# A change to a kernel

A Trainium2 kernel in raw Bass. Each change is traced through the code before it is run; then its result is given, and at the end why.

## The inputs

From the reference program:

~~~python
D_MODEL = 1024
BATCH = 1
SEQ = 1024
DEPTH = 2
CTX_LEN = 256
GRID_W = 64
NORM_EPS = 1e-6
MLSTM_WIDTH = 512
MLSTM_HEADS = 4
MLSTM_HEAD_DIM = MLSTM_WIDTH // MLSTM_HEADS
MLSTM_CHUNK = 64
RWKV_WIDTH = 512
RWKV_HEAD_DIM = 64
RWKV_HEADS = RWKV_WIDTH // RWKV_HEAD_DIM
RWKV_DECAY_LORA = 64
RWKV_ICLR_LORA = 64
RWKV_LN_EPS = 64e-5
HGRN_WIDTH = 512
HGRN_HEADS = 4
HGRN_CHUNK = 32
HYENA_WIDTH = 512
HYENA_BANDS = 16
HYENA_POS_DIM = 1 + 2 * HYENA_BANDS
HYENA_FILTER_HIDDEN = 64
HYENA_SIN_FREQ = 1.0
HYENA_FAST_DECAY = 0.3
HYENA_SLOW_DECAY = 1.5
HYENA_TARGET = 1e-2
HYENA_MOD_SHIFT = 0.05
EVEN_SPLITS = (MLSTM_WIDTH,) * 5 + (4 * MLSTM_HEADS,) + (RWKV_WIDTH,) * 4 + (2 * RWKV_DECAY_LORA, 2 * RWKV_ICLR_LORA)
EVEN_IN = sum(EVEN_SPLITS)
ODD_SPLITS = (HGRN_WIDTH,) * 5 + (HYENA_WIDTH,) * 4
ODD_IN = sum(ODD_SPLITS)
MIX_WIDTH_EVEN = MLSTM_WIDTH + RWKV_WIDTH
MIX_WIDTH_ODD = HGRN_WIDTH + HYENA_WIDTH
kernel_name = 'hybrid_mlstm_rwkv7_hgrn2_hyena_dit'
~~~

The reference program's inputs, by name, type and shape:

~~~text
x: float32 [1, 1024, 1024]
c: float32 [1, 1024]
ctx: float32 [1, 256, 1024]
c_ctx: float32 [1024]
l0_norm_g: float32 [1024]
l0_mod_w: float32 [1024, 3072]
l0_mod_b: float32 [3072]
l0_w_in: float32 [1024, 4880]
l0_w_out: float32 [1024, 1024]
l0_mlstm_conv_w: float32 [3, 1024]
l0_mlstm_gate_b: float32 [16]
l0_mlstm_norm_g: float32 [512]
l0_rwkv_mu: float32 [3, 512]
l0_rwkv_w0: float32 [2, 512]
l0_rwkv_w_up: float32 [2, 64, 512]
l0_rwkv_a0: float32 [2, 512]
l0_rwkv_a_up: float32 [2, 64, 512]
l0_rwkv_k_k: float32 [512]
l0_rwkv_k_a: float32 [512]
l0_rwkv_r_k: float32 [8, 64]
l0_rwkv_ln_w: float32 [512]
l0_rwkv_ln_b: float32 [512]
hgrn_lower_bounds: float32 [2, 512]
l1_norm_g: float32 [1024]
l1_mod_w: float32 [1024, 3072]
l1_mod_b: float32 [3072]
l1_w_in: float32 [1024, 4608]
l1_w_out: float32 [1024, 1024]
l1_hgrn_norm_g: float32 [512]
l1_hyena_short_w: float32 [3, 1536]
l1_hyena_short_b: float32 [1536]
l1_hyena_w1: float32 [33, 64]
l1_hyena_b1: float32 [64]
l1_hyena_w2: float32 [64, 64]
l1_hyena_b2: float32 [64]
l1_hyena_w3: float32 [64, 1024]
l1_hyena_bias: float32 [512]
final_norm_g: float32 [1024]
~~~

## The kernel

This version passes the check below. Parts that the changes do not touch are left out, as marked.

~~~python
from contextlib import ExitStack
import numpy as np
import concourse.bass as bass
from concourse import mybir
F32 = mybir.dt.float32
U32 = mybir.dt.uint32
ALU = mybir.AluOpType
ACT = mybir.ActivationFunctionType
AX = mybir.AxisListType
P = 128
D = 1024
KT = D // P
CTX, LAT = 256, 1024
TOK = CTX + LAT
TILES = TOK // P
CTX_TILES = CTX // P
W = 512
WT = W // P
# ... lines 19 to 24 left out
R_HEADS, R_DIM, R_CHUNK = 8, 64, 64
# ... lines 26 to 57 left out
class Program:
# ... lines 59 to 68 left out
        self.psum = ctx.enter_context(nc.psum_tensor("psum", [P, 8, BANK], F32))
        self.consts = self.keep("consts", [P, N_CONSTS])
        self.params = self.keep("params", [P, N_PARAMS])
    def keep(self, name, shape, dtype=F32):
        return self.ctx.enter_context(self.nc.sbuf_tensor(name, shape, dtype))
# ... lines 74 to 86 left out
    def const(self, name, rows=P):
        at, width = CONSTS[name]
        return self.consts[0:rows, at:at + width]
    def param(self, name, i, rows=P):
        at = PARAMS[name][0] + i
        return self.params[0:rows, at:at + 1]
# ... lines 93 to 97 left out
        def _(sp):
            for dst, of in copies:
                sp.dma_start(dst, of).then_inc(copied, 16)
            sp.wait_ge(copied, 16 * len(copies))
def stage_modulated_norm(p, layer, x, gate_dram, hT):
# ... lines 103 to 116 left out
    squares_ready = p.semaphore("norm_squares_ready")
# ... lines 118 to 127 left out
    with ExitStack() as local:
# ... lines 129 to 138 left out
        with nc.Block() as block:
# ... lines 140 to 183 left out
            def _(act):
                nc.scalar.activation(
                    silu[:, :, :], p.params[:, at_c:at_c + 16].rearrange("p (r k) -> p k r", r=2), ACT.Silu).then_inc(silu_ready, 1)
                for i in range(TILES):
                    act.wait_ge(x_loaded[i % SLOTS], 16 * (i // SLOTS + 1))
                    if i:
                        act.wait_ge(squares_ready, i)
                    nc.scalar.activation(junk[:, :], xt[:, i % SLOTS, :], ACT.Square,
                                         accum_out=stat[:, i, 0:1]).then_inc(squares_ready, 1)
                    act.wait_ge(mean_ready, i + 1)
                    nc.scalar.activation(stat[:, i, 2:3], stat[:, i, 1:2], ACT.Sqrt).then_inc(root_ready, 1)
# ... lines 195 to 206 left out
            def _(dve):
                def norm(i):
                    dve.wait_ge(squares_ready, i + 1)
# ... lines 210 to 248 left out
def stage_project(p, name, hT, w_dram, jobs, finish={}, silu={}, store={}, loads=(), norm=None):
# ... lines 250 to 258 left out
    roots_ready = p.semaphore("project_roots_ready")
# ... lines 260 to 285 left out
    with ExitStack() as local:
        weight = local.enter_context(nc.sbuf_tensor(f"project_weight_{name}", [P, SLOTS, KT, W], F32))
        if norm is not None:
            assert not finish
            squares = local.enter_context(nc.sbuf_tensor(f"project_squares_{name}", [P, 2, W], F32))
            stat = local.enter_context(nc.sbuf_tensor(f"project_stat_{name}", [P, 4, TILES, WT], F32))
            by_head = lambda a: a.rearrange("p (h n) -> p h n", h=WT)
        with nc.Block() as block:
            @block.sync
            def _(sp):
                for b, (col, width, *_) in enumerate(jobs):
                    if b >= SLOTS:
                        sp.wait_ge(products_ready, ends[b - SLOTS])
                    src = (p.dram[col].rearrange("(k p) n -> p k n", p=P) if isinstance(col, str)
                           else w_view[:, :, col:col + width])
                    sp.dma_start(weight[:, b % SLOTS, :, 0:width], src).then_inc(weight_loaded[b % SLOTS], 16)
# ... lines 302 to 316 left out
            def _(act):
                if norm is not None:
                    act.wait_ge(means_ready, 1)
                    nc.scalar.activation(stat[:, 2], stat[:, 1], ACT.Sqrt).then_inc(roots_ready, 1)
# ... lines 321 to 341 left out
            def _(dve):
# ... lines 343 to 347 left out
                if norm is not None:
# ... lines 349 to 352 left out
                    dve.wait_ge(roots_ready, 1)
                    then(nc.vector.reciprocal(stat[:, 3], stat[:, 2]))
                    for t in range(TILES):
                        wide = stat[:, 3, t, :].unsqueeze(2).broadcast_to([P, WT, P])
                        nc.vector.tensor_tensor(by_head(norm[:, t, :]), by_head(norm[:, t, :]), wide, ALU.mult).then_inc(normed, 1)
# ... lines 358 to 364 left out
            def _(pool):
                for dst, of in loads:
                    nc.gpsimd.dma_start(dst, of).then_inc(side_loaded, 16)
                if norm is not None:
                    for b in range(2):
                        for t in range(TILES):
# ... lines 371 to 375 left out
                            nc.gpsimd.tensor_tensor(norm[:, t, :], norm[:, t, :], jobs[b][3][:, t, :], ALU.mult).then_inc(gated, 1)
# ... lines 377 to 389 left out
    before, here, after = taps
# ... lines 391 to 398 left out
def stage_gate_rows(p, gate_i, gate_f, rows, carry):
# ... lines 400 to 407 left out
    with ExitStack() as local:
# ... lines 409 to 415 left out
        with nc.Block() as block:
# ... lines 417 to 430 left out
            def _(dve):
# ... lines 432 to 440 left out
                nc.vector.tensor_scalar(gate_f[:, :], gate_f[:, :], p.param("gate_b_f", 0, R), None, ALU.add).then_inc(biased, 1)
# ... lines 442 to 472 left out
def stage_gate_columns(p, rows, carry, sel, cols, carry_wide):
# ... lines 474 to 479 left out
    with nc.Block() as block:
        @block.tensor
        def _(pe):
            for n, name in enumerate(kinds):
                for c in range(TILES):
                    last = nc.tensor.transpose(p.psum[:, n, c * R:(c + 1) * R], rows[name][:, c * P:(c + 1) * P],
                                               p.const("ident")[0:R, 0:R])
                last.then_inc(turned, 1)
            for r in range(2 * M_HEADS):
                last = nc.tensor.matmul(p.psum[:, 4, r * TILES:(r + 1) * TILES], sel[0:R, r * P:(r + 1) * P],
                                        carry[:, :], start=True, stop=True)
            last.then_inc(turned, 1)
        @block.vector
        def _(dve):
            for n in range(4):
                dve.wait_ge(turned, n + 1)
                nc.vector.tensor_copy(cols[:, n], p.psum[:, n, 0:TILES * R].rearrange("p (c r) -> p c r", r=R)).then_inc(copied, 1)
            dve.wait_ge(turned, 5)
            nc.vector.tensor_copy(carry_wide[:, :, :],
                                              p.psum[:, 4, 0:8 * TILES].rearrange("p (r c) -> p r c", c=TILES)).then_inc(copied, 1)
def stage_turn(p, kT, k_tok):
# ... lines 501 to 504 left out
    with nc.Block() as block:
        @block.tensor
        def _(pe):
            for i in range(TILES):
                if i >= 8:
                    pe.wait_ge(copied, i - 7)
                for h in range(WT):
                    last = nc.tensor.transpose(p.psum[:, i % 8, h * P:(h + 1) * P], kT[:, h, i * P:(i + 1) * P],
                                               p.const("ident"))
                last.then_inc(turned, 1)
        @block.scalar
        def _(act):
            for i in range(TILES):
                act.wait_ge(turned, i + 1)
                nc.scalar.copy(k_tok[:, i, :, :], p.psum[:, i % 8, :].rearrange("p (h n) -> p h n", h=WT)).then_inc(copied, 1)
# ... lines 520 to 523 left out
def stage_mlstm_scan(p, qT, kT, k_tok, v_aug, rows, cols, carry_wide, sel, caps, y):
    nc = p.nc
    H, C = M_HEADS, M_CHUNK
# ... lines 527 to 538 left out
    with ExitStack() as local:
# ... lines 540 to 544 left out
        keys = sb("keys", [P, 2, H, P])
        num = sb("num", [P, 2, H, P + 1])
        den = sb("den", [P, 2, 3, H])
        with nc.Block() as block:
            @block.tensor
            def _(pe):
# ... lines 551 to 562 left out
                for i, (d, c) in enumerate(steps):
# ... lines 564 to 588 left out
                    for h in range(H):
                        last = nc.tensor.matmul(p.psum[:, update[0] + h // 2, (h % 2) * (P + 1):(h % 2 + 1) * (P + 1)],
                                                keys[:, i % 2, h, :], v_aug[:, c, h, :], start=True, stop=True)
                    last.then_inc(sig["update_ready"], 1)
            @block.scalar
            def _(act):
                for i, (d, c) in enumerate(steps):
                    act.wait_ge(sig["capped"], H * (i + 1))
                    if i >= 2:
                        act.wait_ge(sig["inside_ready"], i - 1)
                    nc.scalar.activation(weight[:, i % 2], capped[:, i % 2], ACT.Exp).then_inc(sig["weights_exp"], 1)
            @block.gpsimd
            def _(pool):
                for i, (d, c) in enumerate(steps):
                    if i >= 2:
                        pool.wait_ge(sig["update_ready"], i - 1)
                    nc.gpsimd.tensor_tensor(
                        keys[:, i % 2], k_tok[:, c], col(3, c, d).unsqueeze(2).broadcast_to([P, H, P]), ALU.mult).then_inc(sig["keys_scaled"], 1)
# ... lines 607 to 662 left out
def stage_heads_rmsnorm(p, y, gate, gate_dram, tiles, heads_eps):
    nc = p.nc
    H = WT
    p.begin_stage()
    squares = p.semaphore("hn_squares")
    sums = p.semaphore("hn_sums")
    roots = p.semaphore("hn_roots")
    done = p.semaphore("hn_done")
    gate_loaded = p.semaphore("hn_gate_loaded")
    with ExitStack() as local:
        sq = local.enter_context(nc.sbuf_tensor(f"hn_squares_t{len(tiles)}", [P, 2, W], F32))
        st = local.enter_context(nc.sbuf_tensor(f"hn_stat{len(tiles)}", [P, TILES, 3, H], F32))
        with nc.Block() as block:
            @block.sync
            def _(sp):
                sp.dma_start(gate, gate_dram).then_inc(gate_loaded, 16)
            @block.scalar
            def _(act):
                for i, t in enumerate(tiles):
                    if i >= 2:
                        act.wait_ge(sums, 2 * i - 2)
                    nc.scalar.activation(sq[:, i % 2, :], y[:, t, :], ACT.Square).then_inc(squares, 1)
                for i, t in enumerate(tiles):
                    act.wait_ge(sums, 2 * i + 2)
                    nc.scalar.activation(st[:, i, 1, :], st[:, i, 1, :], ACT.Sqrt).then_inc(roots, 1)
            @block.gpsimd
            def _(pool):
                pool.wait_ge(gate_loaded, 16)
                for i, t in enumerate(tiles):
                    pool.wait_ge(squares, i + 1)
                    nc.gpsimd.tensor_tensor(y[:, t, :], y[:, t, :], gate[:, t, :], ALU.mult).then_inc(done, 1)
            @block.vector
            def _(dve):
                for i, t in enumerate(tiles):
                    dve.wait_ge(squares, i + 1)
# ... lines 698 to 700 left out
                for i, t in enumerate(tiles):
                    dve.wait_ge(roots, i + 1)
# ... lines 703 to 707 left out
def stage_turn_back(p, y, tiles, scale, shift, factor, mix, first, offset=0):
# ... lines 709 to 714 left out
    with ExitStack() as local:
        mixT = local.enter_context(nc.sbuf_tensor(f"back_mixT{first}_{len(tiles)}", [P, WT, TOK], F32))
        with nc.Block() as block:
            @block.tensor
            def _(pe):
                for i, t in enumerate(tiles):
                    if i >= 8:
                        pe.wait_ge(copied, WT * (i - 7))
                    for h in range(WT):
                        last = nc.tensor.transpose(p.psum[:, i % 8, h * P:(h + 1) * P], y[:, t, h * P:(h + 1) * P],
                                                   p.const("ident"))
                    last.then_inc(turned, 1)
            @block.scalar
            def _(act):
                for i, t in enumerate(tiles):
                    act.wait_ge(turned, i + 1)
                    for h in range(WT):
                        nc.scalar.activation(mixT[:, h, offset + t * P:offset + (t + 1) * P],
                                                         p.psum[:, i % 8, h * P:(h + 1) * P], ACT.Identity,
                                                         scale=scale(h), bias=shift(h) if shift else 0.0).then_inc(copied, 1)
            @block.gpsimd
            def _(pool):
                if factor is not None:
                    for i, t in enumerate(tiles):
                        pool.wait_ge(copied, WT * (i + 1))
                        out = mixT[:, :, t * P:(t + 1) * P]
                        nc.gpsimd.tensor_tensor(out, out, factor[:, :, t * P:(t + 1) * P], ALU.mult).then_inc(multiplied, 1)
            @block.sync
            def _(sp):
                sp.wait_ge(copied, WT * len(tiles))
                if factor is not None:
                    sp.wait_ge(multiplied, len(tiles))
                at = offset + tiles[0] * P
                sp.dma_start(mix[first:first + WT, :, at:TOK].rearrange("k p t -> p k t"), mixT[:, :, at:TOK]).then_inc(stored, 16)
                sp.wait_ge(stored, 16)
def mlstm_branch(p, free, hT, mix):
    nc = p.nc
    w_in = p.dram["l0_w_in"]
    with ExitStack() as outer:
        so = lambda name, shape: outer.enter_context(nc.sbuf_tensor(name, shape, F32))
        y = so("m_y", [P, TILES, W])
        with ExitStack() as inner:
# ... lines 757 to 764 left out
            with ExitStack() as gates:
                sg = lambda name, shape: gates.enter_context(nc.sbuf_tensor(name, shape, F32))
                gate_rows = sg("m_gates", [GATE_ROWS, 2, TOK])
                with ExitStack() as raws:
                    raw = raws.enter_context(nc.sbuf_tensor("m_raw", [P, WT, TOK], F32))
                    conv = lambda out, which: (lambda then, j: conv3(
                        nc, then, out[:, j, :], raw[:, j, :], [p.param("conv_w", 8 * tap + WT * which + j) for tap in range(3)]))
# ... lines 772 to 780 left out
                    def _(pool):
                        nc.gpsimd.memset(v_aug[:, :, :, P:P + 1], 1.0)
# ... lines 783 to 792 left out
        stage_project(p, "mo", hT, w_in, [
            (3 * W, W, ACT.Sigmoid, gate_o, True, (0, TILES)), (4 * W, W, ACT.Silu, gate_z, True, (0, TILES))], norm=y)
        stage_turn_back(p, y, range(TILES), lambda h: p.param("m_norm_g", h), None, None, mix, 0)
R_CHUNKS = TOK // R_CHUNK
R_PAIRS = R_HEADS // 2
# ... lines 798 to 805 left out
        before = (s < t) if d == 0 else (s > t)
# ... lines 807 to 816 left out
def const_spread():
    out = np.zeros((2 * TILES, TILES, P), np.float32)
    for i in range(TILES):
        for h in range(2):
            out[2 * i + h, i, R_DIM * h:R_DIM * (h + 1)] = 1
# ... lines 822 to 829 left out
        def _(dve):
            mu = p.params[:, at:at + 12]
            nc.vector.tensor_scalar(taps[:, 0, :], mu, 0.5, None, ALU.mult).then_inc(made, 1)
            nc.vector.tensor_scalar(taps[:, 1, :], mu, -1.0, 1.0, ALU.mult, ALU.add).then_inc(made, 1)
def token_shift(nc, raw, outs, taps, which):
    def finish(then, j):
        n = which * WT + j
        for i, (rows, out) in enumerate(outs):
            side, here = taps[rows, 0, n:n + 1], taps[rows, 1, n:n + 1]
            last = conv3(nc, then, out[:, j, :], raw[rows, j, :], [side, here, side])
            if i < len(outs) - 1:
                then(last)
        return last
    return finish
def lora_products(nc, p, up, down, d, j, bank):
    for n, (at, width) in enumerate(GROUPS):
# ... lines 846 to 852 stand in the diff
    lora_ready = p.semaphore("rp_lora_ready")
    lora_read = p.semaphore("rp_lora_read")
    logs_ready = p.semaphore("rp_logs_ready")
    exps_ready = p.semaphore("rp_exps_ready")
    squares_ready = p.semaphore("rp_squares_ready")
    norms_ready = p.semaphore("rp_norms_ready")
    roots_ready = p.semaphore("rp_roots_ready")
    inverse_ready = p.semaphore("rp_inverse_ready")
    inverse_turned = p.semaphore("rp_inverse_turned")
    inverse_copied = p.semaphore("rp_inverse_copied")
    inverse_spread = p.semaphore("rp_inverse_spread")
    spread_loaded = p.semaphore("rp_spread_loaded")
    raw_keys_ready = p.semaphore("rp_raw_keys_ready")
    pair_done = p.semaphore("rp_pair_done")
    r_loaded, kr_loaded = p.semaphores("rp_r_loaded", 2), p.semaphores("rp_kr_loaded", 2)
    kk_ready = p.semaphore("rp_kk_ready")
    kk_moved = p.semaphores("rp_kk_moved", 2)
    half_e = -float(np.exp(-0.5))
    with ExitStack() as local:
        sb = lambda name, shape: local.enter_context(nc.sbuf_tensor(f"rp_{name}{d}", shape, F32))
        log_w, rate, decay = sb("log_w", [P, TOK]), sb("rate", [P, TOK]), sb("decay", [P, TOK])
        kk_buffers, norm, grown = sb("kk", [P, 2, TOK]), sb("norm", [P, TOK]), sb("grown", [P, TOK])
        carry_on = sb("carry_on", [P, TOK])
        r_in, kr_in = sb("r_in", [P, 2, TOK]), sb("kr_in", [P, 2, TOK])
        if d == 0:
            norms, inverse_rows, spread = sb("norms", [P, 3, 2 * TILES]), sb("inverse_rows", [2 * TILES, P]), sb("spread", [2 * TILES, TOK])
        chunked = lambda a: a.rearrange("p (c t) -> p c t", t=R_CHUNK)
        order = slice(None) if d == 0 else slice(None, None, -1)
        first, last_of_chunk = (0, R_CHUNK - 1) if d == 0 else (R_CHUNK - 1, 0)
        with nc.Block() as block:
            @block.sync
            def _(sp):
                if d == 0:
                    sp.dma_start(spread[:, :], p.dram["const_spread"]).then_inc(spread_loaded, 16)
                for j in range(R_PAIRS):
                    if j >= 2:
                        sp.wait_ge(pair_done, j - 1)
                    sp.dma_start(r_in[:, j % 2, :], r_dram[j]).then_inc(r_loaded[j % 2], 16)
# ... lines 891 to 904 stand in the diff
                    lora_products(nc, p, up[:, 0], down[:, 0], d, j, 0)
# ... lines 906 to 916 stand in the diff
                    pe.wait_ge(spread_loaded, 16)
                    pe.wait_ge(inverse_copied, j + 1)
                    for t in range(TILES):
# ... lines 920 to 937 stand in the diff
                    for n, (at, width) in enumerate(GROUPS):
                        nc.scalar.activation(rate[:, at:at + width], p.psum[:, 3 + n, 0:width], ACT.Sigmoid,
                                             bias=p.param("r_a0", WT * d + j)).then_inc(lora_read, 1)
                    if d == 0:
                        act.wait_ge(inverse_turned, j + 1)
                        nc.scalar.copy(inverse_rows[:, :], p.psum[0:2 * TILES, 7, 0:P]).then_inc(inverse_copied, 1)
                    act.wait_ge(logs_ready, j + 1)
                    nc.scalar.activation(log_w[:, :], log_w[:, :], ACT.Exp).then_inc(exps_ready, 1)
# ... lines 946 to 951 stand in the diff
                def then(instruction):
                    made[0] += 1
                    instruction.then_inc(chain, 1)
# ... lines 955 to 969 stand in the diff
                    dve.wait_ge(lora_read, 6 * (j + 1))
                    then(nc.vector.tensor_scalar(log_w[:, :], log_w[:, :], half_e, None, ALU.mult))
                    then(nc.vector.tensor_tensor_scan(decay[:, order], carry_on[:, order], log_w[:, order], 0.0, ALU.mult, ALU.add))
                    nc.vector.tensor_tensor(log_w[:, :], decay[:, :], log_w[:, :], ALU.subtract).then_inc(logs_ready, 1)
                    if d == 0:
# ... lines 975 to 980 stand in the diff
                    dve.wait_ge(exps_ready, 3 * (j + 1))
                    for q in range(2):
                        rows = slice(R_DIM * q, R_DIM * q + R_DIM)
                        nc.vector.tensor_tensor(queries[rows, j, :, q, :], chunked(kk[rows, :]), chunked(log_w[rows, :]), ALU.mult)
                        nc.vector.tensor_tensor(queries[rows, j, :, 1 - q, :], chunked(grown[rows, :]), chunked(rT[rows, :]), ALU.mult)
                    then(nc.vector.tensor_copy(chunk_decay[:, j, :], chunked(grown[:, :])[:, :, last_of_chunk]))
                    then(nc.vector.tensor_tensor(norm[:, :], kk, rate[:, :], ALU.mult))
                    for q in range(2):
                        rows = slice(R_DIM * q, R_DIM * q + R_DIM)
                        last = nc.vector.scalar_tensor_tensor(keys[rows, j, :, q, :], chunked(norm[rows, :]), -1.0, chunked(decay[rows, :]),
                                                              ALU.mult, ALU.mult)
                    then(last)
                    then(nc.vector.tensor_scalar(rate[:, :], rate[:, :], p.param("r_k_a", j), mix_k[:, j:j + 1], ALU.mult, ALU.add))
                    then(nc.vector.tensor_tensor(rate[:, :], rate[:, :], krT, ALU.mult))
                    for q in range(2):
                        rows = slice(R_DIM * q, R_DIM * q + R_DIM)
                        last = nc.vector.tensor_tensor(keys[rows, j, :, 1 - q, :], chunked(rate[rows, :]), chunked(decay[rows, :]), ALU.mult)
                    last.then_inc(pair_done, 1)
                    dve.wait_ge(pair_done, j + 1)
def stage_rwkv_scan(p, d, queries, keys, vT, chunk_decay, y):
    nc = p.nc
    C, J = R_CHUNK, R_PAIRS
# ... lines 1003 to 1015 left out
    with ExitStack() as local:
# ... lines 1017 to 1037 left out
        with nc.Block() as block:
            @block.sync
            def _(sp):
                sp.dma_start(own[:, :], p.dram["const_rwkv"][:, d * R_MASKS:(d + 1) * R_MASKS]).then_inc(masks_loaded, 16)
            @block.tensor
            def _(pe):
                for i in range(0, N, 2):
                    def turn(lane, what, turned):
                        for j in range(J):
                            last = nc.tensor.transpose(bank(lane, 3)[:, j * P:(j + 1) * P], what(j, steps[i + lane]), p.const("ident"))
                        last.then_inc(turned, 1)
                    def between_levels(n):
                        for lane in range(2):
                            s = i + lane
                            if n == 0:
                                turn(lane, lambda j, c: keys[:, j, c, :, :].rearrange("p k t -> p (k t)"), sig["keys_turned"])
# ... lines 1054 to 1056 left out
                            elif n == 2:
                                pe.wait_ge(sig["v_copied"], s + 1)
                                turn(lane, lambda j, c: queries[:, j, c, :, :].rearrange("p k t -> p (k t)"), sig["queries_turned"])
# ... lines 1060 to 1066 left out
                    for lane in range(2):
# ... lines 1068 to 1071 left out
                        for j, q in both:
                            nc.tensor.matmul(bank(lane, q)[:, j * P:(j + 1) * P], keys[part(q), j, c, :, :],
                                             queries[part(q), j, c, :, :], start=True, stop=True)
                        for j, q in both:
                            last = nc.tensor.matmul(bank(lane, 2)[part(q), j * C:(j + 1) * C], queries[part(q), j, c, q, :],
                                                    keys[part(q), j, c, q, :], start=True, stop=True)
# ... lines 1078 to 1106 left out
                    for lane in range(2):
# ... lines 1108 to 1115 left out
                        for j, q in both:
                            nc.tensor.matmul(output(j, q), queries[part(q), j, c, 1 - q, :], state[part(q), j, :], start=(j == 0), stop=False)
# ... lines 1118 to 1161 left out
            def _(dve):
# ... lines 1163 to 1170 left out
                for i in range(0, N, 2):
# ... lines 1172 to 1195 left out
                    for lane in range(2):
# ... lines 1197 to 1203 left out
                        nc.vector.tensor_tensor(
                            state[:, :, :], state[:, :, :], chunk_decay[:, :, c].unsqueeze(2).broadcast_to([P, J, C]), ALU.mult).then_inc(sig["state_ready"], 1)
# ... lines 1206 to 1210 left out
def stage_rwkv_bonus(p, r_dram, kr_dram, vT, down, up, mix_k, bonus):
# ... lines 1212 to 1219 left out
    r_loaded, kr_loaded = p.semaphores("rp_r_loaded", 2), p.semaphores("rp_kr_loaded", 2)
    with ExitStack() as local:
# ... lines 1222 to 1224 left out
        r_in, kr_in = sb("r_in", [P, 2, TOK]), sb("kr_in", [P, 2, TOK])
        with nc.Block() as block:
            @block.sync
            def _(sp):
                for j in range(R_PAIRS):
                    if j >= 2:
                        sp.wait_ge(products_ready, j - 1)
                    sp.dma_start(r_in[:, j % 2, :], r_dram[j]).then_inc(r_loaded[j % 2], 16)
                    sp.dma_start(kr_in[:, j % 2, :], kr_dram[j]).then_inc(kr_loaded[j % 2], 16)
            @block.tensor
            def _(pe):
                for j in range(R_PAIRS):
# ... lines 1237 to 1240 left out
                    lora_products(nc, p, up[:, 1], down[:, 1], 0, j, 0)
                    lora_products(nc, p, up[:, 1], down[:, 1], 1, j, 3).then_inc(rates_ready, 1)
                    pe.wait_ge(products_ready, j + 1)
                    for n, (at, width) in enumerate(GROUPS):
                        nc.tensor.matmul(p.psum[:, n, 0:width], p.const("head_ones"),
                                                         rates[:, 0, at:at + width], start=True, stop=True).then_inc(sums_ready, 1)
            @block.scalar
            def _(act):
                for j in range(R_PAIRS):
                    act.wait_ge(rates_ready, j + 1)
                    if j:
                        act.wait_ge(sums_ready, 3 * j)
                    for d in range(2):
                        for n, (at, width) in enumerate(GROUPS):
                            nc.scalar.activation(rates[:, d, at:at + width], p.psum[:, 3 * d + n, 0:width],
                                                                 ACT.Sigmoid, bias=p.param("r_a0", WT * d + j)).then_inc(rates_read, 1)
            @block.vector
            def _(dve):
# ... lines 1259 to 1263 left out
                then(nc.vector.tensor_scalar(double[:, :], mix_k[:, :], 2.0, None, ALU.mult))
                for j in range(R_PAIRS):
# ... lines 1266 to 1268 left out
                    dve.wait_ge(kr_loaded[j % 2], 16 * (j // 2 + 1))
                    then(nc.vector.tensor_tensor(r0, r0, rates[:, 1, :], ALU.add))
                    then(nc.vector.tensor_scalar(r0, r0, p.param("r_k_a", j), double[:, j:j + 1], ALU.mult, ALU.add))
                    then(nc.vector.tensor_tensor(r0, r0, kr_in[:, j % 2, :], ALU.mult))
                    nc.vector.scalar_tensor_tensor(r0, r0, p.param("r_r_k", j), r_in[:, j % 2, :], ALU.mult, ALU.mult).then_inc(products_ready, 1)
                    for n, (at, width) in enumerate(GROUPS):
                        dve.wait_ge(sums_ready, 3 * j + n + 1)
                        for rows, late in ((slice(0, R_DIM), R_CHUNK), (slice(R_DIM, P), 0)):
# ... lines 1277 to 1279 left out
def stage_rwkv_layernorm(p, y, bonus, factor, factor_dram):
    nc = p.nc
    H = R_HEADS
# ... lines 1283 to 1288 left out
    roots = p.semaphore("rl_roots")
    chain = p.semaphore("dve_chain")
    factor_loaded = p.semaphore("rl_factor_loaded")
    with ExitStack() as local:
# ... lines 1293 to 1295 left out
        wide = lambda a: a.unsqueeze(2).broadcast_to([P, H, R_DIM])
        with nc.Block() as block:
            @block.sync
            def _(sp):
                sp.dma_start(factor, factor_dram).then_inc(factor_loaded, 16)
                sp.wait_ge(factor_loaded, 16)
            @block.tensor
            def _(pe):
                for t in range(TILES):
                    if t >= 8:
                        pe.wait_ge(added, t - 7)
                    for j in range(WT):
                        last = nc.tensor.transpose(p.psum[:, t % 8, j * P:(j + 1) * P], bonus[:, j, t * P:(t + 1) * P], p.const("ident"))
                    last.then_inc(turned, 1)
            @block.scalar
            def _(act):
                for t in range(TILES):
                    act.wait_ge(centred, t + 1)
                    if t >= 2:
                        act.wait_ge(sums, t - 1)
                    nc.scalar.activation(sq[:, t % 2, :], y[:, t, :], ACT.Square).then_inc(squared, 1)
                act.wait_ge(sums, TILES)
                nc.scalar.activation(st[:, :, 2, :], st[:, :, 2, :], ACT.Sqrt).then_inc(roots, 1)
            @block.vector
            def _(dve):
# ... lines 1321 to 1325 left out
                for t in range(TILES + 1):
                    if t < TILES:
# ... lines 1328 to 1332 left out
                        then(nc.vector.tensor_scalar(st[:, t, 1, :], st[:, t, 0, :], 1.0 / R_DIM, None, ALU.mult))
                        nc.vector.tensor_tensor(yt, yt, wide(st[:, t, 1, :]), ALU.subtract).then_inc(centred, 1)
                    if t:
                        dve.wait_ge(squared, t)
                        then(nc.vector.tensor_reduce(st[:, t - 1, 3, :], by_head(sq[:, (t - 1) % 2, :]), AX.X, ALU.add))
                        nc.vector.tensor_scalar(st[:, t - 1, 2, :], st[:, t - 1, 3, :], 1.0 / R_DIM, R_LN_EPS, ALU.mult, ALU.add).then_inc(sums, 1)
                dve.wait_ge(roots, 1)
# ... lines 1340 to 1343 left out
def rwkv_branch(p, arena, hT, mix, spill):
# ... lines 1345 to 1347 left out
    operands = lambda a: a.rearrange("p (j c k t) -> p j c k t", j=R_PAIRS, c=R_CHUNKS, k=2)
    wide = lambda a: a.rearrange("p (j t) -> p j t", j=WT)
    with ExitStack() as outer:
        so = lambda name, shape: outer.enter_context(nc.sbuf_tensor(name, shape, F32))
        vT = so("r_vT", [P, WT, R_CHUNK + TOK])
        down, up = so("r_down", [P, 2, TOK]), so("r_up", [P, 2, W])
        taps, mix_k = so("r_taps", [P, 2, 12]), so("r_mix_k", [P, WT])
        chunk_decay = so("r_chunk_decay", [P, R_PAIRS, R_CHUNKS])
        raw, shifted = wide(free[:, 0:WT * TOK]), wide(free[:, WT * TOK:])
        stage_shift_taps(p, taps)
        spilled = lambda n: spill[n].rearrange("k p t -> p k t")
        every, even, odd = slice(0, P), slice(0, R_DIM), slice(R_DIM, P)
        parts = ([(every, shifted)], [(every, shifted)], [(even, vT[even, :, R_CHUNK:]), (odd, vT[odd, :, 0:TOK])])
        stage_project(
            p, "r", hT, w_in,
            [(M_IN + i * W, W, ACT.Silu if i == 3 else ACT.Copy, raw, False, GROUPS) for i in range(4)]
            + [(M_IN + 4 * W, P, ACT.Tanh, down[:, 0], False, GROUPS), (M_IN + 4 * W + P, P, ACT.Copy, down[:, 1], False, GROUPS)],
            finish={i: token_shift(nc, raw, outs, taps, i) for i, outs in enumerate(parts)},
            store={0: lambda j: (spill[1, j], shifted[:, j, :]), 1: lambda j: (spill[2, j], shifted[:, j, :]),
                   3: lambda j: (spill[0, j], raw[:, j, :])},
            loads=[(up[:, 0, :], p.dram["w_up"]), (up[:, 1, :], p.dram["a_up"])])
        with nc.Block() as block:
            @block.vector
            def _(dve):
                nc.vector.memset(vT[even, :, 0:R_CHUNK], 0.0)
                nc.vector.memset(vT[odd, :, TOK:], 0.0)
                at = PARAMS["r_k_a"][0]
                nc.vector.tensor_scalar(mix_k[:, :], p.params[:, at:at + WT], -1.0, 1.0, ALU.mult, ALU.add)
# ... lines 1376 to 1382 stand in the diff
        stage_rwkv_layernorm(p, y, bonus, factor, spilled(0))
        stage_turn_back(p, y, range(TILES), lambda h: p.param("r_ln_w", h), lambda h: p.param("r_ln_b", h), factor, mix, WT)
LAT_GROUPS = ((256, 512, 0), (768, 512, 512))
LAT_TILES = range(CTX_TILES, TILES)
FILTER_HIDDEN, FILTER_POS, BANDS = 64, 33, 16
def stage_output(p, layer, arena, mix, gate_dram, x, tiles, x_out, stored, final_gain=None):
    nc = p.nc
    p.begin_stage()
    rows_loaded = p.semaphores("out_rows_loaded", KT)
    loaded = p.semaphore("out_loaded")
# ... lines 1393 to 1396 left out
    squares_ready = p.semaphore("out_squares_ready")
    roots_ready = p.semaphore("out_roots_ready")
# ... lines 1399 to 1402 left out
    with ExitStack() as local:
# ... lines 1404 to 1413 left out
        with nc.Block() as block:
# ... lines 1415 to 1453 left out
            def _(act):
                if final_gain is not None:
                    for i in range(len(tiles)):
                        act.wait_ge(summed, i + 1)
                        if i:
                            act.wait_ge(squares_ready, i)
                        nc.scalar.activation(junk[:, :], res[:, i % 2, :], ACT.Square,
                                                                accum_out=stat[:, i, 0:1]).then_inc(squares_ready, 1)
                        act.wait_ge(roots_ready, 2 * i + 1)
                        nc.scalar.activation(stat[:, i, 2:3], stat[:, i, 1:2], ACT.Sqrt).then_inc(roots_ready, 1)
            @block.vector
            def _(dve):
# ... lines 1466 to 1471 left out
                for i, t in enumerate(tiles):
# ... lines 1473 to 1482 left out
                    if final_gain is not None:
                        dve.wait_ge(squares_ready, i + 1)
                        nc.vector.tensor_scalar(stat[:, i, 1:2], stat[:, i, 0:1], 1.0 / D, EPS, ALU.mult, ALU.add).then_inc(roots_ready, 1)
                        dve.wait_ge(roots_ready, 2 * i + 2)
# ... lines 1487 to 1494 left out
        before = (s < t) if d == 0 else (s > t)
# ... lines 1496 to 1509 left out
            def _(act):
                act.wait_ge(chain, 3)
                nc.scalar.activation(t[:, 1:3, :], t[:, 1:3, :], ACT.Exp).then_inc(exps, 1)
# ... lines 1513 to 1531 left out
def stage_hgrn(p, arena, qT, gates, v, bound, y):
    nc = p.nc
    H, C, L = G_HEADS, G_CHUNK, G_LEVELS
# ... lines 1535 to 1545 left out
    SLOT = L * LAT + LAT + TOK
    slot = lambda u: arena[:, (u % 2) * SLOT:(u % 2 + 1) * SLOT]
    level = lambda u, n: slot(u)[:, n * LAT:(n + 1) * LAT]
    q_decayed = lambda u: slot(u)[:, L * LAT:(L + 1) * LAT]
    k_decayed = lambda u: slot(u)[:, (L + 1) * LAT:]
# ... lines 1551 to 1554 left out
    with ExitStack() as local:
# ... lines 1556 to 1563 left out
        keys = sb("keys", [P, 2, P])
        masks = local.enter_context(nc.sbuf_tensor("g_masks", [P, (2 * L + 1) * P], mybir.dt.uint8))
        mask = lambda d, n: masks[:, (2 * L if n == L else d * L + n) * P:][:, 0:P].unsqueeze(1).broadcast_to([P, 4, P])
        with nc.Block() as block:
            @block.sync
            def _(sp):
                sp.dma_start(slot(1)[:, 0:(2 * L + 1) * P], p.dram["const_hgrn"]).then_inc(masks_loaded, 16)
            @block.scalar
            def _(act):
# ... lines 1573 to 1588 left out
                for u, (d, h) in enumerate(units):
# ... lines 1590 to 1595 left out
                    for i, c in enumerate(scan_order(d, TILES, CTX_TILES)):
# ... lines 1597 to 1599 left out
                        nc.scalar.copy(keys[:, i % 2, :], p.psum[:, 4 + i % 2, 0:P]).then_inc(sig["keys_copied"], 1)
# ... lines 1601 to 1621 left out
            def _(dve):
# ... lines 1623 to 1661 left out
                def scale_keys(u, n):
                    d, h = units[u]
                    if n < L:
                        _, keyed = halves(level(u, n), n, d)
                        _, kk = halves(k[:, u % 2, CTX:TOK], n, d)
                        dve.wait_ge(sig["exps_ready"], u * (UP + 1) + n + 2)
                        nc.vector.tensor_tensor(keyed, keyed, kk, ALU.mult).then_inc(sig["keyed"], 1)
                dve.wait_ge(masks_loaded, 16)
                then(nc.vector.tensor_copy(masks[:, :], slot(1)[:, 0:(2 * L + 1) * P]))
# ... lines 1671 to 1708 left out
            def _(pe):
                for u, (d, h) in enumerate(units):
# ... lines 1711 to 1730 left out
                    for i, c in enumerate(scan_order(d, TILES, CTX_TILES)):
# ... lines 1732 to 1734 left out
                        nc.tensor.transpose(p.psum[:, 4 + i % 2, 0:P], k_decayed(u)[:, c * C:(c + 1) * C],
                                                                    p.const("ident")).then_inc(sig["keys_turned"], 1)
# ... lines 1737 to 1749 left out
def hgrn_branch(p, arena, hT, mix):
    nc = p.nc
    w_in = p.dram["l1_w_in"]
    with ExitStack() as outer:
        so = lambda name, shape: outer.enter_context(nc.sbuf_tensor(name, shape, F32))
# ... lines 1755 to 1774 left out
F_TILES = LAT // 2 // P
def const_hyena():
# ... lines 1777 to 1788 left out
    down = np.stack([m.reshape(KT, P, F_TILES, P).transpose(2, 1, 0, 3).reshape(F_TILES, P, LAT) for m in (cos, sin)], axis=2)
    up = np.stack([m.T.reshape(F_TILES, P, LAT) for m in (cos, sin)], axis=2)
# ... lines 1791 to 1820 left out
            def _(sp):
                for dst, name in ((positions, "positions"), (w1, "l1_hyena_w1"), (w2, "l1_hyena_w2"), (w3, "l1_hyena_w3")):
                    sp.dma_start(dst[:, :], p.dram[name]).then_inc(loaded, 16)
                for t in range(KT):
                    if t >= 2:
                        sp.wait_ge(windowed, 2 * (t - 1))
                    sp.dma_start(window[:, t % 2, :], p.dram["window"][t]).then_inc(window_loaded[t % 2], 16)
# ... lines 1828 to 1846 left out
            def _(act):
                for layer in range(2):
                    act.wait_ge(reduced, layer + 1)
                    nc.scalar.activation(hidden[:, :], angle[:, :], ACT.Sin).then_inc(hidden_ready, 1)
                for t in range(KT):
                    act.wait_ge(windowed, 2 * (t + 1))
                    if t >= 2:
                        act.wait_ge(summed, 2 * (t - 1))
                    nc.scalar.activation(size[:, t % 2], taps[:, t % 2], ACT.Abs).then_inc(absolute, 1)
            @block.gpsimd
            def _(pool):
                for t in range(KT):
                    pool.wait_ge(absolute, t + 1)
                    for n in range(2):
                        if t + n:
                            pool.wait_ge(summed, 2 * t + n)
                        if t + n:
                            nc.gpsimd.tensor_tensor(magnitudes[:, :], magnitudes[:, :], size[:, t % 2, n], ALU.add).then_inc(summed, 1)
                        else:
                            nc.gpsimd.tensor_copy(magnitudes[:, :], size[:, 0, 0]).then_inc(summed, 1)
# ... lines 1867 to 1900 left out
        before, here, after = (p.param("short_w", 3 * WT * tap + n) for tap in range(3))
# ... lines 1902 to 1904 left out
        last = nc.vector.scalar_tensor_tensor(o[:, 0:LAT - 1], r[:, 1:LAT], after, o[:, 0:LAT - 1], ALU.mult, ALU.add)
# ... lines 1906 to 1917 left out
        def _(pe):
            for t in range(KT):
                at = slice((t % 4) * P, (t % 4 + 1) * P)
                for j in range(WT):
                    by_parity = uT[:, j, :].rearrange("p (n e) -> p e n", e=2)
                    last = nc.tensor.transpose(p.psum[:, t, j * P:(j + 1) * P], by_parity[:, t // 4, at], p.const("ident"))
                last.then_inc(turned, 1)
        @block.scalar
        def _(act):
            for t in range(KT):
                act.wait_ge(turned, t + 1)
                nc.scalar.copy(u_tok[:, t, :], p.psum[:, t, :]).then_inc(copied, 1)
        @block.gpsimd
        def _(pool):
            nc.gpsimd.tensor_tensor(x0T[:, :, :], x0T[:, :, :], zT[:, :, :], ALU.mult)
# ... lines 1933 to 1946 left out
            def _(sp):
                for f in range(F_TILES):
                    if f >= 2:
                        sp.wait_ge(sums_ready, 2 * (f - 1))
                    sp.dma_start(matrix[:, f % 2], p.dram["transform"][f]).then_inc(loaded[f % 2], 16)
# ... lines 1952 to 1965 left out
            def _(act):
                for m in range(2 * F_TILES):
                    act.wait_ge(sums_ready, m + 1)
                    if m:
                        act.wait_ge(combined, m)
                    nc.scalar.copy(odd[:, :, :], p.psum[:, 4 * (m % 2) + 2:4 * (m % 2) + 4, :]).then_inc(odd_copied, 1)
# ... lines 1972 to 1998 left out
def stage_transform_back(p, real, imag, magnitudes, uT, x0T, mix):
# ... lines 2000 to 2002 left out
    norms_ready = p.semaphore("b_norms_ready")
# ... lines 2004 to 2009 left out
    with ExitStack() as local:
        matrix = local.enter_context(nc.sbuf_tensor("b_matrix", [P, 2, 2, LAT], F32))
        norm = local.enter_context(nc.sbuf_tensor("b_norm", [P, 2, WT], F32))
        with nc.Block() as block:
            @block.sync
            def _(sp):
                for f in range(F_TILES):
                    if f >= 2:
                        sp.wait_ge(used, f - 1)
                    sp.dma_start(matrix[:, f % 2], p.dram["transform_back"][f]).then_inc(loaded[f % 2], 16)
                sp.wait_ge(done, WT)
                sp.dma_start(mix[WT:2 * WT, :, CTX:TOK].rearrange("k p t -> p k t"), uT[:, :, :]).then_inc(stored, 16)
                sp.wait_ge(stored, 16)
            @block.tensor
            def _(pe):
# ... lines 2025 to 2027 left out
                last.then_inc(norms_ready, 1)
                pe.wait_ge(norms_ready, 2)
# ... lines 2030 to 2042 left out
            def _(dve):
                dve.wait_ge(norms_ready, 1)
                nc.vector.tensor_scalar(norm[:, 0, :], p.psum[:, 0, 0:WT], float(LAT), None, ALU.mult).then_inc(chain, 1)
                dve.wait_ge(chain, 1)
                nc.vector.reciprocal(norm[:, 1, :], norm[:, 0, :]).then_inc(norms_ready, 1)
                for j in range(WT):
                    nc.vector.tensor_scalar(uT[:, j, :], uT[:, j, :], p.param("y_bias", j), None, ALU.mult).then_inc(biased, 1)
                dve.wait_ge(norms_ready, 2)
# ... lines 2051 to 2058 left out
def hyena_branch(p, arena, hT, mix):
# ... lines 2060 to 2063 left out
    with ExitStack() as outer:
        so = lambda name, shape: outer.enter_context(nc.sbuf_tensor(name, shape, F32))
# ... lines 2066 to 2164 left out
~~~

## The check

Each version is built for the chip and then run in the instruction-level simulator with its race detector on. The run must end, and the outputs must be finite and agree with the reference within bounds. A version can fail by a data race, a semaphore race, a deadlock, NaN or inf, wrong values, a read of memory that it has not written, or a refusal by the build. The simulator fills memory that was never written with NaN and refuses most reads of bytes that still belong to an earlier tile.

## Change 1, to the kernel above

~~~diff
--- before.py
+++ after.py
@@ -846,7 +846,7 @@
         last = nc.tensor.matmul(p.psum[:, bank + n, 0:width], up[64 * d:64 * d + 64, j * P:(j + 1) * P],
                                 down[64 * d:64 * d + 64, at:at + width], start=True, stop=True)
     return last
-def stage_rwkv_prepare(p, d, r_dram, kr_dram, kk_dram, down, up, mix_k, queries, keys, chunk_decay):
+def stage_rwkv_prepare(p, d, r_dram, kr_dram, kk_dram, down, up, mix_k, queries, keys, chunk_decay, squares):
     nc = p.nc
     p.begin_stage()
     chain = p.semaphore("dve_chain")
@@ -891,14 +891,24 @@
                     sp.dma_start(kr_in[:, j % 2, :], kr_dram[j]).then_inc(kr_loaded[j % 2], 16)
                     if d == 1:
                         sp.dma_start(kk_buffers[:, j % 2, :], kk_dram[j]).then_inc(kk_moved[j % 2], 16)
+            @block.gpsimd
+            def _(pool):
                 if d == 0:
                     for j in range(R_PAIRS):
-                        sp.wait_ge(kk_ready, j + 1)
-                        sp.dma_start(kk_dram[j], kk_buffers[:, j % 2, :]).then_inc(kk_moved[j % 2], 16)
+                        pool.wait_ge(kk_ready, j + 1)
+                        nc.gpsimd.dma_start(kk_dram[j], kk_buffers[:, j % 2, :]).then_inc(kk_moved[j % 2], 16)
                     for slot in range(2):
-                        sp.wait_ge(kk_moved[slot], 16 * R_PAIRS // 2)
+                        pool.wait_ge(kk_moved[slot], 16 * R_PAIRS // 2)
             @block.tensor
             def _(pe):
+                def sum_squares(j):
+                    pe.wait_ge(squares_ready, j + 1)
+                    for t in range(TILES):
+                        last = nc.tensor.matmul(p.psum[:, 6, 2 * t:2 * t + 2], squares[:, t * P:(t + 1) * P],
+                                                p.const("head_ones")[:, 0:P:R_DIM], start=True, stop=True)
+                    last.then_inc(norms_ready, 1)
+                if d == 0:
+                    sum_squares(0)
                 for j in range(R_PAIRS):
                     if j:
                         pe.wait_ge(lora_read, 6 * j)
@@ -906,11 +916,6 @@
                     lora_products(nc, p, up[:, 1], down[:, 1], d, j, 3).then_inc(lora_ready, 1)
                     if d == 1:
                         continue
-                    pe.wait_ge(squares_ready, j + 1)
-                    for t in range(TILES):
-                        last = nc.tensor.matmul(p.psum[:, 6, 2 * t:2 * t + 2], norm[:, t * P:(t + 1) * P],
-                                                p.const("head_ones")[:, 0:P:R_DIM], start=True, stop=True)
-                    last.then_inc(norms_ready, 1)
                     pe.wait_ge(inverse_ready, j + 1)
                     nc.tensor.transpose(p.psum[0:2 * TILES, 7, 0:P], norms[:, 2, :], p.const("ident")).then_inc(inverse_turned, 1)
                     pe.wait_ge(lora_read, 6 * j + 3)
@@ -920,18 +925,22 @@
                         last = nc.tensor.matmul(p.psum[:, t // 4, (t % 4) * P:(t % 4 + 1) * P], spread[:, t * P:(t + 1) * P],
                                                 inverse_rows[:, :], start=True, stop=True)
                     last.then_inc(inverse_spread, 1)
+                    if j + 1 < R_PAIRS:
+                        sum_squares(j + 1)
                     pe.wait_ge(kk_ready, j + 1)
             @block.scalar
             def _(act):
+                def roots(j):
+                    act.wait_ge(raw_keys_ready, j + 1)
+                    nc.scalar.activation(squares[:, :], kk_buffers[:, j % 2, :], ACT.Square).then_inc(squares_ready, 1)
+                    act.wait_ge(norms_ready, j + 1)
+                    nc.scalar.activation(norms[:, 0, :], p.psum[:, 6, 0:2 * TILES], ACT.Sqrt).then_inc(roots_ready, 1)
+                if d == 0:
+                    roots(0)
                 for j in range(R_PAIRS):
+                    act.wait_ge(lora_ready, j + 1)
                     if j:
                         act.wait_ge(pair_done, j)
-                    if d == 0:
-                        act.wait_ge(raw_keys_ready, j + 1)
-                        nc.scalar.activation(norm[:, :], kk_buffers[:, j % 2, :], ACT.Square).then_inc(squares_ready, 1)
-                        act.wait_ge(norms_ready, j + 1)
-                        nc.scalar.activation(norms[:, 0, :], p.psum[:, 6, 0:2 * TILES], ACT.Sqrt).then_inc(roots_ready, 1)
-                    act.wait_ge(lora_ready, j + 1)
                     for n, (at, width) in enumerate(GROUPS):
                         nc.scalar.activation(log_w[:, at:at + width], p.psum[:, n, 0:width], ACT.Sigmoid,
                                              bias=p.param("r_w0", WT * d + j)).then_inc(lora_read, 1)
@@ -946,6 +955,8 @@
                     nc.scalar.activation(grown[:, :], decay[:, :], ACT.Exp).then_inc(exps_ready, 1)
                     act.wait_ge(exps_ready, 3 * j + 2)
                     nc.scalar.activation(decay[:, :], decay[:, :], ACT.Exp, scale=-1.0).then_inc(exps_ready, 1)
+                    if d == 0 and j + 1 < R_PAIRS:
+                        roots(j + 1)
             @block.vector
             def _(dve):
                 made = [0]
@@ -955,15 +966,20 @@
                     dve.wait_ge(chain, made[0])
                 then(nc.vector.memset(carry_on[:, :], 1.0))
                 then(nc.vector.memset(chunked(carry_on[:, :])[:, :, first], 0.0))
+                def raw_keys(j):
+                    dve.wait_ge(kr_loaded[j % 2], 16 * (j // 2 + 1))
+                    if j >= 2:
+                        dve.wait_ge(kk_moved[j % 2], 16 * (j // 2))
+                    nc.vector.tensor_scalar(kk_buffers[:, j % 2, :], kr_in[:, j % 2, :], p.param("r_k_k", j), None,
+                                            ALU.mult).then_inc(raw_keys_ready, 1)
+                if d == 0:
+                    raw_keys(0)
                 for j in range(R_PAIRS):
                     dve.wait_ge(r_loaded[j % 2], 16 * (j // 2 + 1))
                     dve.wait_ge(kr_loaded[j % 2], 16 * (j // 2 + 1))
                     rT, krT = r_in[:, j % 2, :], kr_in[:, j % 2, :]
                     kk = kk_buffers[:, j % 2, :]
                     if d == 0:
-                        if j >= 2:
-                            dve.wait_ge(kk_moved[j % 2], 16 * (j // 2))
-                        nc.vector.tensor_scalar(kk, krT, p.param("r_k_k", j), None, ALU.mult).then_inc(raw_keys_ready, 1)
                         dve.wait_ge(roots_ready, j + 1)
                         then(nc.vector.tensor_scalar(norms[:, 1, :], norms[:, 0, :], 1e-12, None, ALU.max))
                         nc.vector.reciprocal(norms[:, 2, :], norms[:, 1, :]).then_inc(inverse_ready, 1)
@@ -975,6 +991,8 @@
                         dve.wait_ge(inverse_spread, j + 1)
                         spread_inverse = p.psum[:, 0:3, :].rearrange("p b n -> p (b n)")[:, 0:TOK]
                         nc.vector.tensor_tensor(kk, kk, spread_inverse, ALU.mult).then_inc(kk_ready, 1)
+                        if j + 1 < R_PAIRS:
+                            raw_keys(j + 1)
                         dve.wait_ge(kk_ready, j + 1)
                     else:
                         dve.wait_ge(kk_moved[j % 2], 16 * (j // 2 + 1))
@@ -1376,7 +1394,8 @@
         y = so("r_y", [P, TILES, W])
         queries, keys = operands(arena[:, 0:KT * TOK]), operands(free)
         for d in range(2):
-            stage_rwkv_prepare(p, d, spill[1], spill[2], spill[3], down, up, mix_k, queries, keys, chunk_decay)
+            stage_rwkv_prepare(p, d, spill[1], spill[2], spill[3], down, up, mix_k, queries, keys, chunk_decay,
+                               y.rearrange("p t n -> p (t n)")[:, 0:TOK])
             stage_rwkv_scan(p, d, queries, keys, vT, chunk_decay, y)
         bonus, factor = wide(arena[:, 0:WT * TOK]), wide(free[:, 0:WT * TOK])
         stage_rwkv_bonus(p, spill[1], spill[2], vT, down, up, mix_k, bonus)
~~~

### Trace

1. Hunks in order.
 - `stage_rwkv_prepare` gains an argument, `squares`.
 - The `kk_dram` stores and their closing waits move from sync to a new gpsimd block (`kk_ready`, `kk_moved[0..1]`).
 - PE gains `sum_squares(j)`: PSUM bank 6, `squares_ready`, `norms_ready`, called once before the loop.
 - The old in-loop norm matmuls go.
 - `sum_squares(j + 1)` follows `inverse_spread`.
 - ScalarE gains `roots(j)` (Square into `squares`, Sqrt into `norms[:, 0, :]`), called before the loop and at the end of each trip; `lora_ready` is now waited before `pair_done`.
 - VectorE gains `raw_keys(j)`, called before the loop and after the `kk_ready` product.
 - The caller passes `y` flattened, columns 0 to 1280.

2. The scratch. `y` is [128, 10, 512], 5120 columns, so 0:1280 fits, and no SBUF is added. Could `y` hold live data? `y = so("r_y", ...)` is allocated just before the `for d` loop and the diff context shows nothing writing it in between, so pair d=0 finds no value there. For d=1, where `y` holds the first scan's result, every use of `squares` sits under `if d == 0`, or on PE after the `continue`. The scan of d=0 could not previously rely on initial contents, since none were written. The scratch is therefore dead whenever it is written.
 The call `y.rearrange(...)` is on the tensor itself rather than on a slice; the printed language example reshapes a tensor in that way. The flattening is contiguous, and the operand steps one row in dim 0.

3. VectorE, `raw_keys`. j=0 before the loop: waits `kr_loaded[0] >= 16`, writes `kk_buffers` slot 0, `raw_keys_ready` = 1. In pair 0, after the kk product, `raw_keys(1)` waits `kr_loaded[1] >= 16` and writes slot 1. In pair 1, `raw_keys(2)` waits `kr_loaded[0] >= 32`. Does that load arrive? Sync issues load 2 after `pair_done >= 1`, and pair 0 ends before pair 1 begins, so it does. It also waits `kk_moved[0] >= 16`: store 0 needs only `kk_ready >= 1`. In pair 2, `raw_keys(3)` needs `kr_loaded[1] >= 32`, load 3 needing `pair_done >= 2`, already reached. No cycle there.

4. Overwriting slot 0 by `raw_keys(2)`: its earlier readers are pair 0's products (`dve.wait_ge(pair_done, j + 1)` closed that pair), store 0 (the `kk_moved` wait), and Square(0) (VectorE passed `roots_ready >= 1`, after Square). Is `kk` visible when pair 1 multiplies it by `spread_inverse`? `raw_keys_ready` 2 is observed by ScalarE, which later raises `roots_ready` 2, which VectorE waits on. The same-engine read is ordered by semaphore, not by the drain, which by the Trainium skill's VectorE page does not make a same-engine read-after-write safe.

5. Early read of `kr_in`: the overwrite of slot 1 by load 3 waits `pair_done >= 2`, after `raw_keys(1)` and pair 1. Waits for 16 on `kr_loaded[0]` are past before load 2 can raise it to 32, so no foreign increment meets them.

6. PE, j=0: `sum_squares(0)` waits `squares_ready >= 1`, writes bank 6, `norms_ready` = 1. Lora products go to banks 0-2 and 3-5. Transpose to bank 7 after `inverse_ready >= 1`; spread matmuls into banks 0-2 after `lora_read >= 3` and `inverse_copied >= 1`. Then `sum_squares(1)` waits `squares_ready >= 2`. Could that block something needed for it? Square(1) needs `raw_keys_ready` 2, which needs VectorE past `inverse_spread >= 1`, already issued, and ScalarE past its three Exps, which need `logs_ready` 1 from `lora_read >= 6`; lora products were issued earlier. PE owes nothing meanwhile. At j=3 the guard stops a fifth call; counts end at four on both sides.

7. ScalarE, j=0: `roots(0)` waits `raw_keys_ready` 1, Square, waits `norms_ready` 1, Sqrt. Then `lora_ready` 1, sigmoids, `inverse_turned` 1, copy, Exps, `roots(1)`. VectorE finishes pair 0 on `exps_ready >= 3`, already raised, so it never needs `roots(1)` for that. In trip 1 `lora_ready >= 2` needs `lora_read >= 6` and `kk_ready >= 1`: both met. `pair_done >= 1` is still waited before `log_w`, `rate` and `decay` are overwritten.

8. Hazards of the early `roots(j+1)`. `squares` overwritten while PE reads it? ScalarE has passed `norms_ready >= j+1`. `norms[:, 0, :]` overwritten while VectorE's max reads it? `raw_keys_ready` j+2 comes after the `then` on that max. Bank 6 written while Sqrt(j) reads it? `squares_ready` j+2 is raised by an instruction behind Sqrt(j) on the strict FIFO of ScalarE, the order the Trainium skill's PSUM page states. `norms[:, 2, :]` against the transpose of pair j: VectorE passed `inverse_spread` j+1, behind that transpose on PE. The removed pre-Square `pair_done` wait guarded `norm`, which ScalarE no longer writes.

9. Banks 0-2: lora(1) overwrites the spread after `pe.wait_ge(kk_ready, j + 1)`, still present. Bank 7 and `inverse_rows`: PE passes `inverse_copied` before the spread, and the next `inverse_turned` follows the spread matmuls in PE order.

10. The gpsimd stores: SBUF to DRAM, plain fp32, legal on SWDGE by the Trainium skill's DMA page. Stores 0 and 2 share `kk_moved[0]`; store 2 needs `kk_ready` 3, after VectorE's wait for 16, so only one is in flight per semaphore. The final waits for 32 keep `kk_dram` complete before d=1 loads it. In d=1 the gpsimd body is empty, as in `stage_turn_back` with `factor` None. `kk_moved` is then raised from sync; `begin_stage` lies in left-out lines, but the stage boundary was already needed for reuse of the same names.

11. Forecast: each moved access keeps an ordering. The riskiest new access is `raw_keys(j + 1)` overwriting a `kk` slot during pair j, closed by `dve.wait_ge(kk_moved[j % 2], 16 * (j // 2))` and the pair-end wait. What remains is unprinted: how the semaphore pool treats the change of queue, and the reshape of the whole tensor `y`. A pass is expected.

Verdict before the run: it passes the check (chance of passing: 83 in 100).

### Result

The version passed the check.

## Why change 1 passed

A near version deadlocked:

~~~text
DeadlockException: Deadlock detected!
simulate(): machine quiescent with 44 timeline(s) still parked — deadlock:
  core 0 I-3931: parked on SemWait { wait: SyncWait { sync_type: semaphore, id: 217, ant_name: Some("rp_pair_done_12"), wait_mode: sem_ge_imm, wait_value: Some(2), wait_reg: None }, receive_overhead_ns: 0 }
  core 0 I-4012: parked on SemWait { wait: SyncWait { sync_type: semaphore, id: 208, ant_name: Some("rp_squares_ready_12"), wait_mode: sem_ge_imm, wait_value: Some(3), wait_reg: None }, receive_overhead_ns: 29 }
[cut]
~~~

From that version to this one:

~~~diff
--- before.py
+++ after.py
@@ -892,10 +892,12 @@
                     if d == 1:
                         sp.dma_start(kk_buffers[:, j % 2, :], kk_dram[j]).then_inc(kk_moved[j % 2], 16)
+            @block.gpsimd
+            def _(pool):
                 if d == 0:
                     for j in range(R_PAIRS):
-                        sp.wait_ge(kk_ready, j + 1)
-                        sp.dma_start(kk_dram[j], kk_buffers[:, j % 2, :]).then_inc(kk_moved[j % 2], 16)
+                        pool.wait_ge(kk_ready, j + 1)
+                        nc.gpsimd.dma_start(kk_dram[j], kk_buffers[:, j % 2, :]).then_inc(kk_moved[j % 2], 16)
                     for slot in range(2):
-                        sp.wait_ge(kk_moved[slot], 16 * R_PAIRS // 2)
+                        pool.wait_ge(kk_moved[slot], 16 * R_PAIRS // 2)
             @block.tensor
             def _(pe):
~~~

The risky place is `raw_keys(2)`, called inside pair 1 before that pair ends. It waits `dve.wait_ge(kk_moved[j % 2], 16 * (j // 2))`, that is `kk_moved[0] >= 16`, so store 0 must be issued while pair 1 is unfinished. Here it is: gpsimd's first wait is only `pool.wait_ge(kk_ready, j + 1)` with j = 0.

In the near version the stores stood on sync behind all four trips of loads. Sync stops at load 3 on `sp.wait_ge(pair_done, j - 1)`, value 2, which the message shows parked. `pair_done` 2 comes at the end of pair 1, past `raw_keys(2)`, which needs store 0 behind that load: a cycle. `raw_keys_ready` 3 never comes, so Square(2) never runs and PE's `sum_squares(2)` parks on `squares_ready` 3, as printed. VectorE's own park is cut from the message, so its wait on `kk_moved` is inferred from the code.

Before the change the `kk_moved` wait stood at the start of pair 2, with `pair_done` 2 already raised, so sync could pass load 3 and reach the stores.

The rule comes from the code: an engine's block issues in program order, so a wait holds everything behind it. Chip behaviour was not run.

The trace in hindsight. The forecast was right. Step 3 decided it: `raw_keys(2)` waits `kk_moved[0] >= 16` and "store 0 needs only `kk_ready >= 1`", true because the stores have their own gpsimd block. It did not say that the move of queue was what made this so. Step 8 rests bank 6 on ScalarE's FIFO; a semaphore path closes it too: `roots_ready` j+1, VectorE, `raw_keys_ready` j+2, Square(j+1). Step 10 leaned on the left-out `begin_stage` lines, and step 11 doubted those and the reshape of `y`; the pass settles both for the build and the simulator.

To carry over. When a wait is moved earlier in a software-pipelined loop, check what its producer is queued behind on the issuing engine: a store that a trip waits for can never be reached if it stands behind loads that wait for the end of that trip.
